# A change to a kernel

A Trainium2 kernel in raw Bass. Each change is traced through the code before it is run; then its result is given, and at the end why.

## The inputs

From the reference program:

~~~python
D_MODEL = 1024
BATCH = 1
SEQ = 1024
DEPTH = 1
N_Q_HEADS = 8
N_KV_HEADS = 2
HEAD_DIM = 64
GQA_GROUP = N_Q_HEADS // N_KV_HEADS
ATTN_WIDTH = N_Q_HEADS * HEAD_DIM
KV_WIDTH = N_KV_HEADS * HEAD_DIM
WINDOW = 128
BLOCK = 128
N_BUCKETS = 32
MAX_DISTANCE = 128
POOL_WINDOWS = (2, 4, 8, 16)
N_POOL_GROUPS = len(POOL_WINDOWS)
POOL_WIDTH = D_MODEL // 2
POOL_GROUP_DIM = POOL_WIDTH // N_POOL_GROUPS
MIX_WIDTH = ATTN_WIDTH + POOL_WIDTH
IN_WIDTH = ATTN_WIDTH + 2 * KV_WIDTH + POOL_WIDTH
D_FF = 2816
MACARON_WEIGHT = 0.5
PLE_DIM = 256
EPS = 1e-6
NEG_INF = -1e30
kernel_name = "hybrid_swa_sink_pool_macaron_ple"
_drawn_inputs = setup_inputs
def setup_inputs(seed: int = 0) -> dict:
    key = jax.random.key(seed)
    ks = jax.random.split(key, 24)
    f32 = jnp.float32
    def nrm(k, shape, scale):
        return jax.random.normal(k, shape, f32) * scale
    def gain(k, shape):
        return 1.0 + 0.05 * jax.random.normal(k, shape, f32)
    L = DEPTH
    return {
        "x": nrm(ks[0], (BATCH, SEQ, D_MODEL), 1.0),
        "p": nrm(ks[1], (DEPTH, BATCH, SEQ, PLE_DIM), 1.0),
        "ffn1_norm": gain(ks[2], (L, D_MODEL)),
        "ffn1_w_gu": nrm(ks[3], (L, D_MODEL, 2 * D_FF), D_MODEL ** -0.5),
        "ffn1_w_down": nrm(ks[4], (L, D_FF, D_MODEL), D_FF ** -0.5),
        "mix_norm": gain(ks[5], (L, D_MODEL)),
        "w_in": nrm(ks[6], (L, D_MODEL, IN_WIDTH), D_MODEL ** -0.5),
        "q_norm": gain(ks[7], (L, HEAD_DIM)),
        "k_norm": gain(ks[8], (L, HEAD_DIM)),
        "rel_bias": nrm(ks[9], (N_BUCKETS, N_Q_HEADS), 0.5),
        "sinks": nrm(ks[10], (L, N_Q_HEADS), 1.0),
        "pool_w": nrm(ks[11], (L, N_POOL_GROUPS, POOL_GROUP_DIM, POOL_GROUP_DIM), POOL_GROUP_DIM ** -0.5),
        "pool_scale": gain(ks[12], (L, POOL_WIDTH)),
        "w_out": nrm(ks[13], (L, MIX_WIDTH, D_MODEL), MIX_WIDTH ** -0.5),
        "ffn2_norm": gain(ks[14], (L, D_MODEL)),
        "ffn2_w_gu": nrm(ks[15], (L, D_MODEL, 2 * D_FF), D_MODEL ** -0.5),
        "ffn2_w_down": nrm(ks[16], (L, D_FF, D_MODEL), D_FF ** -0.5),
        "ple_norm": gain(ks[17], (L, D_MODEL)),
        "ple_w_gate": nrm(ks[18], (L, D_MODEL, D_MODEL), D_MODEL ** -0.5),
        "ple_b_gate": nrm(ks[19], (L, D_MODEL), 0.02),
        "ple_w_proj": nrm(ks[20], (L, PLE_DIM, D_MODEL), PLE_DIM ** -0.5),
        "ple_post_norm": gain(ks[21], (L, D_MODEL)),
    }
def setup_inputs(seed=0):
    import zlib
    import numpy as np
    out = dict(_drawn_inputs(seed))
    spreads = {}
    factors = {'ffn1_norm': 2.8,
     'q_norm': 8.0,
     'k_norm': 8.0,
     'sinks': 178.351,
     'ffn2_norm': 3.611,
     'ple_norm': 25.298,
     'ple_b_gate': 62.304,
     'ple_post_norm': 9.432,
     'rel_bias': 3.211,
     'pool_scale': 4.248}
    for name, (base, spread) in spreads.items():
        noise = np.random.default_rng([zlib.crc32(name.encode()), seed]).standard_normal(out[name].shape)
        drawn = base * np.exp(spread * noise) if base else spread * noise
        out[name] = __import__('jax').numpy.asarray(drawn.astype(out[name].dtype))
    for name, factor in factors.items():
        out[name] = (out[name] * factor).astype(out[name].dtype)
    return out
~~~

## The kernel

This version passes the check below. Parts that the changes do not touch are left out, as marked.

~~~python
import math
from contextlib import ExitStack
import numpy as np
import concourse.bass as bass
from concourse import mybir
F32 = mybir.dt.float32
F32R = mybir.dt.float32r
ACT = mybir.ActivationFunctionType
ALU = mybir.AluOpType
P = 128
D_MODEL = 1024
SEQ = 1024
N_Q_HEADS = 8
N_KV_HEADS = 2
HEAD_DIM = 64
ATTN_WIDTH = N_Q_HEADS * HEAD_DIM
N_BUCKETS = 32
# ... lines 18 to 23 stand in the diff
EPS = 1e-6
NEG_INF = -1e30
# ... lines 26 to 29 left out
NB = SEQ // P
HB = NB // 2
HPK = N_Q_HEADS // N_KV_HEADS
NG = len(POOL_WINDOWS)
HALO = max(POOL_WINDOWS)
# ... lines 35 to 47 stand in the diff
N_MIXU = 2 * N_IN + 2 * KT
U_POOLW, U_MIX = 0, 1
U_GATE = U_MIX + N_MIXU
SLOTS = 4
# ... lines 52 to 54 left out
PRODUCTS = 7
# ... lines 56 to 67 left out
TR = 10
# ... lines 69 to 71 left out
STEPS = PRODUCTS * FH
# ... lines 73 to 76 left out
LAST = [(0, 1), (1, 3), (3, 5), (5, 7)]
# ... lines 78 to 102 left out
def mix_plan():
    def win(a, what, i=0):
        return ("win", a, what, i)
    plan = [win(0, "k"), win(0, "v"), ("qks", 0, "k", 0), ("qkn", 0, "k", 0), win(0, "q", 0), ("norm", 3)]
# ... lines 107 to 111 left out
    order = [win(0, "q", t) for t in range(1, HPK)] + [win(0, "u", g) for g in range(NG)] + [win(1, "k")]
    tiles = [0, 1, 1, 1, 2, 2, 2, 0]
# ... lines 114 to 130 stand in the diff
        plan += [("qks", 1, "k", 0)] if u == 0 else []
        plan += pooling(u)
        if u:
            plan.append(("pv", u - 1))
        plan.append(("probs", u))
    plan += [win(1, "u", NG - 1), ("pv", NB - 1)]
# ... lines 137 to 170 left out
UNIT_PART = {P1: ("p", 0), P2: ("p", 1), Q6: ("a", 0), Q4: ("a", 1), Q7: ("b", 0), Q5: ("b", 1)}
def gate_part(s, j):
    if s == Q3:
        return GATE_UNITS.index(("c", j // 2)), j % 2
    kind, half = UNIT_PART[s]
    return GATE_UNITS.index((kind, j)), half
UNIT_READ = [max(n for n, x in enumerate(GATE_SEQ) if gate_part(*x)[0] == m) + 1 for m in range(len(GATE_UNITS))]
GATE_OUT = [(0, 2 * j) for j in range(GQ)] + [(1, 2 * j) for j in range(GQ)]
GATE_OUT += [(1, 2 * j + 1) for j in range(GQ)] + [(0, 2 * j + 1) for j in range(GQ)]
LAST_OUT = 4 * GQ - 1
# ... lines 181 to 219 left out
def program(nc, xT, pT, units, gu, wd, poolw, small, const, onehot, rel, band_row, band, hl, e_dram, actc, wdc, x1, out):
    with ExitStack() as ctx:
# ... lines 222 to 225 left out
        def place(name, shape, at, dt=F32):
            assert base <= at and at + size_of(shape) <= limit, (name, at, limit)
            return nc.alloc_sbuf_tensor_at(name, list(shape), dt, offset=at)
        KB = 1024
        r0 = base
        s_at = r0 + 32 * KB
        r2 = s_at + 112 * KB
# ... lines 233 to 235 left out
        def keep(name, shape):
            at = misc[0]
            misc[0] += -(-size_of(shape) // 32) * 32
            return place(name, shape, at)
# ... lines 240 to 246 stand in the diff
        w2 = [place(f"w2_{i}", (P, HALF), block_at(i, 0)) for i in (0, 1)]
        w3 = [place(f"w3_{i}", (P, HALF), block_at(2 + i, 0)) for i in (0, 1)]
# ... lines 249 to 267 left out
                return half_tile((h_hi[0], c_hi) if parts == "hi" else (h_lo[0], c_lo), i, k)
# ... lines 269 to 281 left out
        def t_at(i):
            return r2 + 16 * KB + 4 * KB * i
# ... lines 284 to 303 left out
        q_sb = place("q_sb", (P, HPK, SEQ), r2)
        ub_at = r2 + 16 * KB
        ub = place("ub", (P, NG, UB), ub_at)
# ... lines 307 to 320 stand in the diff
        k_sb = place("k_sb", (P, SEQ), r2 + 52 * KB)
        v_sb = place("v_sb", (P, NB, P), r2 + 56 * KB)
        d_hi = place("d_hi", (P, HALF), r2 + 60 * KB, F32R)
        d_lo = place("d_lo", (P, HALF), r2 + 62 * KB, F32R)
# ... lines 325 to 329 left out
        pj_raw = [place(f"pj_raw{i}", (P, UNIT), t_at(t_slot(FIRST + i))) for i in (0, 1)]
        pj_lo = [place(f"pj_lo{i}", (P, UNIT), t_at(t_slot(FIRST + i)), F32R) for i in (0, 1)]
        def pj_part(i):
            return i // 2, slice(i % 2 * 4 * P, (i % 2 + 1) * 4 * P)
# ... lines 334 to 340 stand in the diff
        gs_hi = {Q7: place("gq7_hi", (P, KH, HALF), r2 + 16 * KB, F32R), Q6: place("gq6_hi", (P, KH, HALF), r2 + 32 * KB, F32R),
                 Q5: place("gq5_hi", (P, KH, HALF), ab, F32R), Q3: place("gq3_hi", (P, KH, HALF), ab + 8 * KB, F32R)}
        gs_lo = {Q7: place("gq7_lo", (P, KH, HALF), r2 + 24 * KB, F32R), Q6: place("gq6_lo", (P, KH, HALF), r2 + 56 * KB, F32R),
# ... lines 344 to 363 left out
            return hf[nrm - 6][:, k, :] if nrm >= 6 else hn[k % 2][:, :]
# ... lines 365 to 371 stand in the diff
            return slice(a * HALF, (a + 1) * HALF)
# ... lines 373 to 378 left out
        bank = [ctx.enter_context(nc.psum_tensor(f"bank{i}", [P, 512], F32)) for i in range(8)]
        main_bank = bank[0:2]
        proj_bank, band_bank = bank[0:4], bank[4]
        score_bank, probsT_bank, pv_bank, sum_bank = bank[2:4], bank[4:6], bank[6], bank[7]
# ... lines 383 to 400 left out
        def sem(name):
            return ctx.enter_context(nc.semaphore(name))
        small_in, const_in, oh_in, rel_in = sem("small_in"), sem("const_in"), sem("oh_in"), sem("rel_in")
# ... lines 404 to 410 left out
        p_in, p_rounded, p_split = [sem(f"p_in{i}") for i in range(3)], sem("p_rounded"), sem("p_split")
# ... lines 412 to 418 stand in the diff
        e_moved = [sem(f"e_moved{i}") for i in range(NET)]
# ... lines 420 to 436 left out
        dn_rounded, dn_split, dn_made, dp_made = sem("dn_rounded"), sem("dn_split"), sem("dn_made"), sem("dp_made")
        w2d_made, x_step, res_added = sem("w2d_made"), sem("x_step"), sem("res_added")
        blk_made, qk_rounded, qk_split = sem("blk_made"), sem("qk_rounded"), sem("qk_split")
# ... lines 440 to 448 stand in the diff
        freed_sem = {"e": e_copied, "act": main_copied, "lo": pool_split, "res": res_added}
        def copied(step):
            kind, value = FREED[MAIN_AT[step]]
            assert kind == "act"
# ... lines 453 to 501 left out
        def step_done(ph, i):
            return dn_count(ph, i // FH, i % FH)
# ... lines 504 to 521 left out
        def _(sp):
# ... lines 523 to 620 left out
            def ffn(ph, first_units):
# ... lines 622 to 624 left out
                for q in range(1, QUADS):
# ... lines 626 to 644 left out
                    if ph == 0 and q == BAND_QUAD:
                        sp.wait_ge(band_row_out, 16)
                        sp.dma_start(band, band_row.unsqueeze(1).to_broadcast([N_Q_HEADS, P, SKEW])).then_inc(band_out, 16)
# ... lines 648 to 653 left out
                for i in range(RING, STEPS):
# ... lines 655 to 674 left out
                        unit_load(first_units.pop(0))
                    if i == 4 * FH:
# ... lines 677 to 685 stand in the diff
                        for a in (0, 1):
                            sp.wait_ge(re_out[a], 16)
# ... lines 688 to 712 left out
                elif n == 7:
                    quad_load(0, 1)
# ... lines 715 to 720 stand in the diff
                    sp.wait_ge(scores_made, 2 * NB)
                    quad_load(1, 0)
# ... lines 723 to 752 left out
        def _(pool):
            steps = [0]
            def link(ins):
                steps[0] += 1
                ins.then_inc(pool_step, 1)
                pool.wait_ge(pool_step, steps[0])
            def pool_input(a, g):
# ... lines 760 to 764 left out
                while reach < w:
                    lo = 2 * reach - 1
# ... lines 767 to 779 left out
                pool.tensor_scalar(u[:, 0:HALO], u[:, HALF:UB], 1.0, 1.0, ALU.mult, ALU.mult).then_inc(pool_in, 1)
            def down_weights(ph):
                blocks = [wdr[:, b // 2, (b % 2) * 2 * P:(b % 2 + 1) * 2 * P] for b in range(4)]
                for c in range(N_WD):
# ... lines 784 to 790 left out
                    for i, (to, one, two) in enumerate([(0, 0, 1), (1, 1, 3), (3, 0, 3), (2, 3, 2)]):
                        pool.tensor_tensor(blocks[to], blocks[one], blocks[two], ALU.add).then_inc(wd_made, 1)
# ... lines 793 to 800 stand in the diff
            link(pool.memset(ub[:, :, 0:HALO], 0.0))
            for step in PLAN:
                if step[0] == "prep":
                    pool_input(*step[1:])
                elif step[0] == "win" and step[2] in ("k", "q") and QKS_AT[step[1:]] < N_PARTS:
# ... lines 806 to 808 left out
                    pool.tensor_tensor(qs_lo[j % 2][:, :], qb[j % 2][:, :], plain(qs_hi[j % 2][:, :]),
                                       ALU.subtract).then_inc(qk_split, 1)
# ... lines 811 to 813 left out
        def _(pe):
# ... lines 815 to 818 left out
            def wait_sum_bank(use):
                i = BANK7_AT[use]
                if i:
                    kind, *which = BANK7[i - 1]
                    done = {"norm": std_made, "qks": qk_std, "vt": v_copied}[kind]
                    pe.wait_ge(done, (QKS_AT[tuple(which)] if kind == "qks" else which[0]) + 1)
# ... lines 825 to 833 left out
            def norm_sum(nrm):
# ... lines 835 to 839 left out
                pe.matmul(norm_bank(nrm)[:, :], ones, acc[nrm % 2][:, :], start=True, stop=True).then_inc(sum_made, 1)
            def e_sums(a):
# ... lines 842 to 844 left out
                pe.matmul(bank[4 + a][:, :], ones, e_root[a][:, :], start=True, stop=True).then_inc(e_sum, 1)
            def terms(ps, s, a, ks, nrm=None, start=True, stop=True):
                for k in ks:
# ... lines 848 to 850 left out
                    last = three(ps[:, :], w_hi[s][:, c], w_lo[s][:, c], h_hi[a][:, k, :], h_lo[a][:, k, :],
# ... lines 852 to 855 left out
            def wait_first_bank(ph, q, u, a):
                b = CONV_BANK[CONV_AT[(q, u, a)]]
                if ph == 0:
                    if b < len(proj_bank):
                        pe.wait_ge(e_copied, 2 * KT - len(proj_bank) + b + 1)
                    elif b == 4:
                        pe.wait_ge(band_copied, 1)
                elif b < 2:
                    pe.wait_ge(res_added, RES_FFN + RES_MIX - 1 + b)
                elif b < 4:
# ... lines 866 to 871 stand in the diff
                    pe.wait_ge(std_made, 4 * ph + 2)
            def first_product(ph, n):
# ... lines 874 to 876 left out
                for k in range(KT):
# ... lines 878 to 882 left out
                    last = three(ps[:, :], t_hi[i][:, c], t_lo[i][:, c], operand("hi", ("h", a, k)),
# ... lines 884 to 886 left out
                last.then_inc(gu_made, 1)
# ... lines 888 to 915 left out
            def product(ph, q, s):
# ... lines 917 to 920 left out
                for kk in range(KH):
# ... lines 922 to 924 left out
                    last = three(ps[:, :], t_hi[i][:, c], t_lo[i][:, c], s_hi(s, kk), s_lo(s, kk),
                                 kk == 0 and s not in (P2, Q3), kk == KH - 1, s in (P2, Q3))
                last.then_inc(gu_made, 1)
            def down(ph):
                for i in range(STEPS):
# ... lines 930 to 932 left out
                    for d in range(KH):
# ... lines 934 to 955 left out
                        last = three(bank2_of(s, d)[:, :], dn_hi[slot][:, c], dn_lo[slot][:, c],
                                     dn_hi[slot][:, 0:HALF], dn_lo[slot][:, 0:HALF],
                                     k == 0 and s not in (P2, Q3), k == FH - 1, s in (P2, Q3))
                        if k == FH - 1 or d == KH - 1:
                            last.then_inc(dn_made, 1)
# ... lines 961 to 976 left out
            for a in (0, 1):
                for d in range(KT):
# ... lines 979 to 982 left out
                    for k in range(PT_TILES):
                        if d == 0:
                            pe.wait_ge(p_split, (k if a == 0 else PT_TILES) + 1)
                        c = slice((j * PT_TILES + k) * P, (j * PT_TILES + k + 1) * P)
                        last = three(proj_bank[n % len(proj_bank)][:, :], pj_hi[s][:, c], pj_lo[s][:, c],
                                     p_hi[:, k, tok(a)], p_lo[:, k, tok(a)], k == 0, k == PT_TILES - 1)
                    last.then_inc(main_made, 1)
                    if n == 6:
                        pe.wait_ge(const_in, 16)
# ... lines 992 to 998 stand in the diff
                b = u // 2
                pe.wait_ge(probsT_copied, u + 1)
# ... lines 1001 to 1012 stand in the diff
                kind = step[0]
# ... lines 1014 to 1034 left out
                elif kind == "vt":
                    pe.wait_ge(main_copied, copied(("win", step[1], "v", 0)))
                    wait_sum_bank(step)
                    for j in range(HB):
                        c = slice(j * P, (j + 1) * P)
                        last = pe.transpose(sum_bank[:, c], vT[:, c], ident)
                    last.then_inc(v_turned, 1)
                elif kind == "scores":
                    u = step[1]
                    b, off = u // 2, (P if u < 2 else 0)
                    if u == 0:
                        pe.wait_ge(res_added, RES_FFN)
                    pe.wait_ge(qk_normed, QKS_AT[(b // HB, "q", HPK - 1)] + 1)
                    if u:
                        pe.wait_ge(scores_biased, HPK * u)
                    for j in (0, 2, 1, 3):
                        kv, h = round_head(u, j)
                        p0, c = kv * HEAD_DIM, (j % 2) * 2 * P
                        last = pe.matmul(score_bank[j // 2][:, c + off:c + 2 * P],
                                         q_sb[p0:p0 + HEAD_DIM, h, b * P:(b + 1) * P],
                                         k_sb[p0:p0 + HEAD_DIM, max(b - 1, 0) * P:(b + 1) * P], start=True, stop=True)
# ... lines 1056 to 1069 stand in the diff
                        pv(step[1])
                elif kind == "pool":
# ... lines 1072 to 1089 left out
                elif kind == "wout":
                    n, m, a = MAIN_AT[step], MIXU_AT[step], step[1]
                    pe.wait_ge(attn_split, NB * (a + 1))
                    if a and step[2] < 2:
                        terms(main_bank[n % 2], m % SLOTS, a, range(HPK), start=False).then_inc(main_made, 1)
# ... lines 1095 to 1122 left out
            for n, (s, j) in enumerate(GATE_SEQ):
                m, half = gate_part(s, j)
                pe.wait_ge(*unit_ready(U_GATE + m))
                wait_gate_bank(s, j)
                for kk in range(KH):
# ... lines 1128 to 1135 left out
                    hi, lo = gate_operand(s, kk)
                    last = three(gate_bank(s, j)[:, :], w_hi[m % SLOTS][:, c], w_lo[m % SLOTS][:, c], hi, lo,
# ... lines 1138 to 1142 left out
        def _(act):
# ... lines 1144 to 1226 left out
            def down(ph):
                na, nb = 4 * ph + 2, 4 * ph + 3
                r = res_base(ph)
                for i in range(EARLY, STEPS):
# ... lines 1231 to 1246 left out
                    if ph == 0 and i == E_STD:
                        for a in (0, 1):
                            act.wait_ge(e_sum, a + 1)
                            act.activation(e_root[a][:, :], bank[4 + a][:, :], ACT.Sqrt, bias=col(C_EPS),
                                           scale=1.0 / D_MODEL).then_inc(e_std, 1)
# ... lines 1252 to 1306 left out
            def round_pj(i):
                s, c = pj_part(i)
                act.wait_ge(pj_in[i], 16)
                act.activation(pj_hi[s][:, c], pj_raw[s][:, c], ACT.Copy).then_inc(pj_rounded, 1)
            def e_tile(n):
# ... lines 1312 to 1314 left out
                act.activation(et[n % NET][:, :], proj_bank[n % len(proj_bank)][:, :], ACT.Copy).then_inc(e_copied, 1)
# ... lines 1316 to 1337 left out
                    round_s(0, "h", 0, n - KT)
            round_first(0, 3)
# ... lines 1340 to 1346 stand in the diff
                x_square(1, k)
            ffn(0)
            for step in PLAN:
                kind = step[0]
                if kind == "win":
# ... lines 1352 to 1354 left out
                    if what == "v":
                        if a:
                            act.wait_ge(v_turned, a)
                        act.activation(vT[:, :], ps, ACT.Copy).then_inc(main_copied, 1)
                    elif what == "u":
                        if a:
                            act.wait_ge(pool_in, i + 1)
                        act.activation(ub[:, i, HALO:UB], ps, ACT.Copy).then_inc(main_copied, 1)
                    else:
                        dst = k_sb[:, tok(a)] if what == "k" else q_sb[:, i, tok(a)]
                        j = QKS_AT[(a, what, i)]
                        act.activation(dst, ps, ACT.Copy).then_inc(main_copied, 1)
# ... lines 1367 to 1372 left out
                elif kind == "qks":
                    i, q = QKS_AT[step[1:]], step[2] == "q"
                    act.wait_ge(qk_sum, i + 1)
                    act.activation(qb[i % 2][:, :], sum_bank[:, :], ACT.Sqrt, bias=col(C_EPSQ if q else C_EPS),
                                   scale=1.0 if q else 1.0 / HEAD_DIM).then_inc(qk_std, 1)
                elif kind == "vt":
                    a = step[1]
                    act.wait_ge(v_turned, a + 1)
                    act.activation(v_sb[:, a * HB:(a + 1) * HB, :], sum_bank[:, :].rearrange("p (b c) -> p b c", b=HB),
                                   ACT.Copy).then_inc(v_copied, 1)
# ... lines 1383 to 1390 left out
                elif kind == "tprep":
# ... lines 1392 to 1414 stand in the diff
                    half, at, ps = values_of(u)
                    act.activation(h_hi[half][at], ps, ACT.Copy).then_inc(attn_rounded, 1)
                elif kind == "pool":
                    n, a, g = MAIN_AT[step], *step[1:]
                    act.wait_ge(main_made, n + 1)
                    act.activation(h_hi[a][:, HPK + g, :], main_bank[n % 2][:, :], ACT.Copy,
                                   scale=col(C_PSCALE + g)).then_inc(pool_rounded, 1)
# ... lines 1422 to 1429 left out
            def gate_copy(j):
                act.wait_ge(main_made, gate_count(P1, j))
                act.activation(gp[j][:, :], gate_bank(P1, j)[:, :], ACT.Copy).then_inc(main_copied, 1)
            def gate_sigmoid(n):
# ... lines 1434 to 1439 left out
                act.activation(gate_sig(n)[:, :], src, ACT.Sigmoid,
                               bias=col(C_BGATE + GATE_OUT[n][1])).then_inc(sig_made, 1)
            def gate_round(s):
                for kk in range(KH):
# ... lines 1444 to 1448 left out
                    act.activation(gs_hi[s][:, kk, :], gs_source(s, kk), ACT.Copy).then_inc(h_rounded, 1)
# ... lines 1450 to 1466 left out
            for c in (0, 1):
                t = slice(c * HALF // 2, (c + 1) * HALF // 2)
                act.wait_ge(gate_mixed, mixed_count("c12", GQ - 1) + c)
                act.activation(gate_sig(LAST_OUT)[:, t], gate_sig(LAST_OUT)[:, t], ACT.Sigmoid,
                               bias=col(C_BGATE + GATE_OUT[LAST_OUT][1])).then_inc(sig_made, 1)
        @block.vector
        def _(dve):
            steps = [0]
            def link(ins):
                steps[0] += 1
                ins.then_inc(dve_step, 1)
                dve.wait_ge(dve_step, steps[0])
# ... lines 1479 to 1510 left out
                dve.tensor_tensor(operand("lo", what), source(what), plain(operand("hi", what)), ALU.subtract).then_inc(s_split, 1)
# ... lines 1512 to 1711 left out
            def down(ph):
# ... lines 1713 to 1751 left out
                for i in range(EARLY, STEPS):
# ... lines 1753 to 1762 left out
                    elif j == J[Q5]:
                        if 1 <= e <= 2 * KH:
                            d, half = (e - 1) // 2, (e - 1) % 2
# ... lines 1766 to 1798 left out
            def ffn(ph):
                first_quads(ph)
                for q in range(2, QUADS):
# ... lines 1802 to 1808 stand in the diff
                dve.tensor_copy(p_hi[at], p_raw[at]).then_inc(p_rounded, 1)
                dve.wait_ge(p_rounded, i + 1)
                dve.tensor_tensor(p_lo[at], p_raw[at], plain(p_hi[at]), ALU.subtract).then_inc(p_split, 1)
            def split_pj(i):
                s, c = pj_part(i)
                dve.wait_ge(pj_rounded, i + 1)
                dve.tensor_tensor(pj_lo[s][:, c], pj_raw[s][:, c], plain(pj_hi[s][:, c]), ALU.subtract).then_inc(pj_split, 1)
# ... lines 1816 to 1819 left out
            split_pj(3)
            for k in range(1, KT):
# ... lines 1822 to 1827 stand in the diff
            for k in range(KT + 1):
                s_tile(0, 0, k)
            split_first(0, 2)
            split_first(0, 3)
            for k in range(1, KT):
                accumulate(1, k)
# ... lines 1834 to 1840 stand in the diff
                kind = step[0]
                if kind == "norm":
# ... lines 1843 to 1852 left out
                elif kind == "qkn":
# ... lines 1854 to 1856 left out
                    link(dve.reciprocal(qb[j % 2][:, :], qb[j % 2][:, :]))
                    t = k_sb[:, tok(a)] if what == "k" else q_sb[:, i, tok(a)]
                    dve.scalar_tensor_tensor(t, t, col(C_KN if what == "k" else C_QN), qb[j % 2][:, :],
# ... lines 1860 to 1890 stand in the diff
                    dve.wait_ge(pool_rounded, POOLS.index((a, g)) + 1)
                    dve.scalar_tensor_tensor(h_lo[a][:, HPK + g, :], main_bank[n % 2][:, :], col(C_PSCALE + g),
                                             plain(h_hi[a][:, HPK + g, :]), ALU.mult, ALU.subtract).then_inc(pool_split, 1)
                elif kind == "wout":
# ... lines 1895 to 1899 left out
                    dve.tensor_tensor(x, x, main_bank[n % 2][:, :], ALU.add).then_inc(res_added, 1)
# ... lines 1901 to 1906 left out
            def gated_out(n):
# ... lines 1908 to 1911 left out
                dve.tensor_tensor(e, e, gate_sig(n)[:, :], ALU.mult).then_inc(gate_gated, 1)
                dve.wait_ge(gate_gated, n + 1)
                dve.tensor_tensor(x, x, e, ALU.add).then_inc(y_made, 1)
            def gate_split(s, kks):
                for kk in kks:
                    dve.wait_ge(h_rounded, gs_count(s, kk))
                    dve.tensor_tensor(gs_lo[s][:, kk, :], gs_source(s, kk), plain(gs_hi[s][:, kk, :]),
                                      ALU.subtract).then_inc(h_split, 1)
            def gate_w2(j):
                dve.wait_ge(main_made, gate_count(Q6, j))
                dve.tensor_tensor(gp[j][:, :], gate_bank(Q6, j)[:, :], gp[j][:, :], ALU.subtract).then_inc(gate_mixed, 1)
# ... lines 1923 to 1942 left out
            def gate_sum(s, kk):
                to, one, two, first = {Q7: (hf[0][:, kk, :], hf[1][:, kk, :], hf[0][:, kk, :], None),
# ... lines 1945 to 1988 left out
            for t in halves:
                dve.tensor_tensor(gp[GQ - 1][:, t], gate_bank(Q3, GQ - 1)[:, t], gp[GQ - 1][:, t],
                                  ALU.add).then_inc(gate_mixed, 1)
            for c, t in enumerate(halves):
                e, x = eg[:, LAST_OUT, t], x_sb[:, d, a * HALF + c * HALF // 2:a * HALF + (c + 1) * HALF // 2]
                dve.wait_ge(sig_made, LAST_OUT + c + 1)
                dve.tensor_tensor(e, e, gate_sig(LAST_OUT)[:, t], ALU.mult).then_inc(gate_gated, 1)
                dve.wait_ge(gate_gated, LAST_OUT + c + 1)
                dve.tensor_tensor(x, x, e, ALU.add).then_inc(y_made, 1)
def build(nc, xT, pT, units, gu, wd, poolw, small, const, onehot, rel, out):
    band_row = nc.dram_tensor("band_row", (N_Q_HEADS, SKEW), F32, kind="Internal").ap()
    hl = nc.dram_tensor("hl", (N_SPLIT, P, 2 * UNIT), F32, kind="Internal").ap()
    band = nc.dram_tensor("band", (N_Q_HEADS, P, SKEW), F32, kind="Internal").ap()
    e_dram = nc.dram_tensor("e_dram", (2, P, KT + 1, HALF), F32, kind="Internal").ap()
    actc = nc.dram_tensor("actc", (2, FH, P, PRODUCTS, HALF), F32, kind="Internal").ap()
    wdc = nc.dram_tensor("wdc", (2, FH, 2, P, 4, HALF // 2), F32, kind="Internal").ap()
# ... lines 2005 to 2028 stand in the diff
    return tiles[QUAD_F]
# ... lines 2030 to 2034 left out
def kernel(x, p, ffn1_norm, ffn1_w_gu, ffn1_w_down, mix_norm, w_in, q_norm, k_norm,
# ... lines 2036 to 2046 left out
    proj = np.asarray(ple_w_proj)[0].reshape(PT_TILES, P, 2, KT // 2, P).transpose(2, 1, 3, 0, 4).reshape(2, P, UNIT)
    units = np.concatenate([proj, pack_square(w_in), pack_square(w_out), pack_square(np.asarray(ple_w_gate)[0])])
    gate_up = np.stack([pack_gate_up(np.asarray(w)[0]) for w in (ffn1_w_gu, ffn2_w_gu)])
    down = np.stack([pack_down(np.asarray(w)[0]) for w in (ffn1_w_down, ffn2_w_down)])
    def by_partition(v):
# ... lines 2052 to 2059 stand in the diff
        np.broadcast_to(np.asarray(sinks).reshape(-1)[rounds], (P, N_Q_HEADS)), eps], axis=1)
    arrays = {
        "xT": f(np.asarray(x)[0].T), "pT": f(np.asarray(p)[0, 0].T), "units": f(units), "gu": f(gate_up), "wd": f(down),
        "poolw": f(np.asarray(pool_w)[0].transpose(1, 0, 2).reshape(P, NG * P)), "small": f(small),
        "const": constants(), "onehot": onehots(), "rel": f(np.asarray(rel_bias)[:, rounds]),
# ... lines 2065 to 2072 left out
~~~

## The check

Each version is built for the chip and then run in the instruction-level simulator with its race detector on. The run must end, and the outputs must be finite and agree with the reference within bounds. A version can fail by a data race, a semaphore race, a deadlock, NaN or inf, wrong values, a read of memory that it has not written, or a refusal by the build. The simulator fills memory that was never written with NaN and refuses most reads of bytes that still belong to an earlier tile.

## Change 1, to the kernel above

~~~diff
--- before.py
+++ after.py
@@ -18,6 +18,7 @@
 MAX_DISTANCE = 128
 POOL_WINDOWS = (2, 4, 8, 16)
 WINDOW = 128
+assert WINDOW == P
 D_FF = 2816
 PLE_DIM = 256
 MACARON_WEIGHT = 0.5
@@ -35,13 +36,16 @@
 FT = D_FF // P
 FH = FT // 2
 UNIT = KT * P
-SKEW = 3 * P
+SKEW = 2 * P
 C_G = {"ffn1": 0, "mix": 8, "ffn2": 16, "ple": 24, "post": 32}
 C_BGATE, C_PSCALE, C_QN, C_KN, C_SINK, C_EPS, C_EPSQ = 40, 48, 52, 53, 54, 62, 63
-N_SMALL = 64
+C_FAR = 64
+N_SMALL = 65
 C_GAIN = [C_G["ffn1"], C_G["mix"], C_G["ffn2"], C_G["ple"]]
 K_ID, K_ONES, K_BLK, K_RC = 0, P, 2 * P, 3 * P
 N_CONST = K_RC + NG * HALO
+K_AHEAD, K_BEHIND = N_CONST, N_CONST + P
+N_CONST_IN = N_CONST + 2 * P
 W_PROJ, W_IN, N_IN = 0, 2, 10
 W_OUT = W_IN + N_IN
 W_GATE = W_OUT + KT
@@ -114,17 +118,18 @@
     for j, step in enumerate(order):
         plan.append(step)
         plan += [("qks", 0, "q", j), ("qkn", 0, "q", j)] if j < HPK else [("vt", 0)] if j == HPK else []
+        plan += [("vd", 0)] if j == HPK + 1 else []
         plan += [("tile", 3, k) for k in range(sum(tiles[:j]), sum(tiles[:j + 1])) if k <= KT]
         if step == win(0, "u", 0):
             plan.append(("prep", 0, 0))
     fill = [win(1, "v"), win(1, "u", 0), win(1, "q", 0), win(1, "u", 1), win(1, "q", 1), win(1, "q", 2),
             win(1, "q", 3), win(1, "u", 2)]
-    ready = {2: [("vt", 1)], 3: [("qks", 1, "q", 0)], 5: [("qks", 1, "q", 1)], 6: [("qks", 1, "q", 2)],
+    ready = {2: [("vt", 1)], 3: [("vd", 1)], 4: [("qks", 1, "q", 0)], 5: [("qks", 1, "q", 1)], 6: [("qks", 1, "q", 2)],
              7: [("qks", 1, "q", 3)]}
     for u in range(NB):
         plan.append(("scores", u))
         plan += split_pool(u)
-        plan += [("qkn", 1, "k", 0)] if u == 1 else []
+        plan += [("qkn", 1, "k", 0)] if u == 2 else []
         for step in ready.get(u, []):
             plan += [step, ("qkn", *step[1:])] if step[0] == "qks" else [step]
         plan.append(fill[u])
@@ -240,7 +245,7 @@
         small_sb = keep("small_sb", (P, N_SMALL))
         const_sb = keep("const_sb", (P, N_CONST))
         stats = keep("stats", (P, 6, HPK))
-        rel_sb = keep("rel_sb", (N_BUCKETS + 1, N_Q_HEADS))
+        rel_sb = keep("rel_sb", (N_BUCKETS, N_Q_HEADS))
         x_sb = place("x_sb", (P, KT, SEQ), r0)
         def block_at(k, a):
             return r0 + 4 * KB * k + 2 * KB * a
@@ -307,14 +312,17 @@
         win_a = place("win_a", (P, UB), ub_at + 4 * NG * UB)
         win_b = place("win_b", (P, UB), ub_at + 4 * (NG + 1) * UB)
         probs_at = ub_at + 4 * (NG + 2) * UB
-        probs = place("probs", (P, HPK, 2 * P), probs_at)
+        probs = place("probs", (P, HPK, P), probs_at)
+        ahead = place("ahead", (P, P), probs_at + 2 * KB)
         probsT = place("probsT", (P, 2, HPK * P), probs_at + 4 * KB)
         qb_at = probs_at + 8 * KB
         assert qb_at + 2 * KB <= r2 + 40 * KB
         qb = [place("qb0", (P, HALF), qb_at), place("qb1", (P, HALF), g0_at[0])]
         pw_hi = place("pw_hi", (P, NG * P), r2 + 40 * KB, F32R)
         pw_lo = place("pw_lo", (P, NG * P), r2 + 42 * KB, F32R)
-        bias = place("bias", (P, N_Q_HEADS, 2 * P), r2 + 44 * KB)
+        bias = place("bias", (P, N_Q_HEADS, P), r2 + 44 * KB)
+        v_apart = place("v_apart", (P, NB - 1, P), r2 + 48 * KB)
+        behind = place("behind", (P, P), r2 + 48 * KB + 512 * (NB - 1))
         qs_hi = [place("qs_hi0", (P, HALF), cb + 38 * KB, F32R), place("qs_hi1", (P, HALF), cb + 32 * KB, F32R)]
         qs_lo = [place("qs_lo0", (P, HALF), qb_at, F32R), place("qs_lo1", (P, HALF), g0_at[0], F32R)]
         blk_r = place("blk_r", (P, P), extra_at + 2 * KB, F32R)
@@ -334,7 +342,7 @@
         et = [place(f"et{i}", (P, HALF), cb + 2 * KB * i) for i in range(NET)]
         warm = place("warm", (P, HALF), cb + 32 * KB)
         gband = place("gband", (N_Q_HEADS, SKEW), cb + 24 * KB)
-        oh_sb = place("oh_sb", (N_BUCKETS + 1, SKEW), t_at(TR))
+        oh_sb = place("oh_sb", (N_BUCKETS, SKEW), t_at(TR))
         e_part = [place("e_acc", (P, HALF), acc_at[1]), place("e_part", (P, HALF), rstd_at[1])]
         e_root = [place(f"e_root{a}", (P, HALF), bb + 2 * KB * a) for a in (0, 1)]
         hf = [place("h0_f", (P, KT, HALF), r2 + 40 * KB), place("h1_f", (P, KT, HALF), r2)]
@@ -365,7 +373,7 @@
         ident = const_sb[:, K_ID:K_ID + P]
         ones = const_sb[:, K_ONES:K_ONES + P]
         blockones = const_sb[:, K_BLK:K_BLK + P]
-        NEGM, SM, ES, DEN, RCP, MX = range(6)
+        NEGM, ES, DEN, RCP = range(4)
         def col(c):
             return small_sb[:, c:c + 1]
         def tok(a):
@@ -412,7 +420,7 @@
         warm_set = sem("warm_set")
         e_back, e_square, e_added, e_parted = (sem(n) for n in ("e_back", "e_square", "e_added", "e_parted"))
         e_root_in, e_sum, e_std, e_rstd = (sem(n) for n in ("e_root_in", "e_sum", "e_std", "e_rstd"))
-        rel_one, band_made, band_copied = sem("rel_one"), sem("band_made"), sem("band_copied")
+        band_made, band_copied = sem("band_made"), sem("band_copied")
         band_row_out, band_out = sem("band_row_out"), sem("band_out")
         bias_in = sem("bias_in")
         e_copied = sem("e_copied")
@@ -440,9 +448,10 @@
         qk_square, qk_sum, qk_std, qk_normed = sem("qk_square"), sem("qk_sum"), sem("qk_std"), sem("qk_normed")
         v_turned, v_copied = sem("v_turned"), sem("v_copied")
         pool_in, pool_rounded, pool_split = sem("pool_in"), sem("pool_rounded"), sem("pool_split")
-        scores_made, scores_biased, max_made, exp_made = sem("scores_made"), sem("scores_biased"), sem("max_made"), sem("exp_made")
+        scores_made, scores_biased, exp_made = sem("scores_made"), sem("scores_biased"), sem("exp_made")
         probs_normed, probs_turned = sem("probs_normed"), sem("probs_turned")
-        probsT_copied = sem("probsT_copied")
+        probsT_copied, probsT_masked = sem("probsT_copied"), sem("probsT_masked")
+        scores_folded, v_parted = sem("scores_folded"), sem("v_parted")
         pv_made, attn_rounded, attn_split = sem("pv_made"), sem("attn_rounded"), sem("attn_split")
         dve_step, pool_step = sem("dve_step"), sem("pool_step")
         y_made, y_out = sem("y_made"), sem("y_out")
@@ -677,9 +686,10 @@
                         if ph == 0:
                             sp.wait_ge(x_step, ph * XS + 3 * KH)
                             skewed = bass.AP(tensor=band.tensor, offset=P - 1,
-                                             ap=[[SKEW - 1, P], [P * SKEW, N_Q_HEADS], [1, 2 * P]])
+                                             ap=[[SKEW - 1, P], [P * SKEW, N_Q_HEADS], [1, P]])
                             sp.wait_ge(band_out, 16)
                             sp.dma_start(bias[:, :, :], skewed).then_inc(bias_in, 16)
+                            sp.dma_start(behind[:, :], const[:, K_BEHIND:K_BEHIND + P]).then_inc(bias_in, 16)
                     if ph == 1 and i == E_FIRST - 1:
                         for j in range(NET):
                             sp.wait_ge(e_moved[j], 16 * (2 * KT // NET))
@@ -715,6 +725,8 @@
             sp.wait_ge(band_copied, 1)
             sp.dma_start(band_row, gband[:, :]).then_inc(band_row_out, 16)
             ffn(0, list(range(U_POOLW, U_MIX + SLOTS)))
+            sp.wait_ge(dn_made, step_done(0, STEPS - 1))
+            sp.dma_start(ahead[:, :], const[:, K_AHEAD:K_AHEAD + P]).then_inc(bias_in, 16)
             for m in range(SLOTS, N_MIXU):
                 unit_load(U_MIX + m)
                 if MIXU[m] == ("wout", 1, 1):
@@ -793,8 +805,8 @@
                         pool.wait_ge(wd_made, 4 * n + i + 1)
                     pool.dma_start(wdc[ph, c // 2, c % 2].rearrange("p (i b) n -> p i (b n)", b=2), wdr[:, :, 0:HALF]).then_inc(wd_out, 16)
             pool.dma_start(small_sb[:, :], small).then_inc(small_in, 16)
-            pool.dma_start(const_sb[:, :], const).then_inc(const_in, 16)
-            pool.dma_start(rel_sb[0:N_BUCKETS, :], rel).then_inc(rel_in, 16)
+            pool.dma_start(const_sb[:, :], const[:, 0:N_CONST]).then_inc(const_in, 16)
+            pool.dma_start(rel_sb[:, :], rel).then_inc(rel_in, 16)
             pool.dma_start(oh_sb[:, :], onehot).then_inc(oh_in, 16)
             down_weights(0)
             pool.wait_ge(dn_made, step_done(0, STEPS - 1))
@@ -866,6 +878,7 @@
                     pe.wait_ge(scores_biased, 2 * NB * HPK)
                 elif b < 6:
                     pe.wait_ge(probsT_copied, 2 * NB)
+                    pe.wait_ge(probsT_masked, 2 * NB - 2)
                 elif b == 6:
                     pe.wait_ge(attn_split, 2 * NB)
                 if b == 7:
@@ -992,7 +1005,6 @@
                         norm_sum(0)
             pe.wait_ge(oh_in, 16)
             pe.wait_ge(rel_in, 16)
-            pe.wait_ge(rel_one, 1)
             pe.matmul(band_bank[0:N_Q_HEADS, 0:SKEW], rel_sb[:, :], oh_sb[:, :], start=True, stop=True).then_inc(band_made, 1)
             ffn(0)
             def pv(u):
@@ -1001,12 +1013,18 @@
                 pe.wait_ge(v_copied, b // HB + 1)
                 if u:
                     pe.wait_ge(attn_split, u)
-                kbs = (1,) if b == 0 else (0, 1)
-                for kb in kbs:
+                if b:
+                    pe.wait_ge(probsT_masked, u - 1)
+                    pe.wait_ge(v_parted, 1 if b < HB else 2)
+                for kv in range(N_KV_HEADS):
+                    d = slice(kv * HEAD_DIM, (kv + 1) * HEAD_DIM)
+                    last = pe.matmul(pv_bank[d, 0:2 * P], v_sb[:, b, d], probsT[:, 0, kv * 2 * P:(kv + 1) * 2 * P],
+                                     start=True, stop=b == 0)
+                if b:
                     for kv in range(N_KV_HEADS):
                         d = slice(kv * HEAD_DIM, (kv + 1) * HEAD_DIM)
-                        last = pe.matmul(pv_bank[d, 0:2 * P], v_sb[:, b - 1 + kb, d],
-                                         probsT[:, kb, kv * 2 * P:(kv + 1) * 2 * P], start=kb == kbs[0], stop=kb == 1)
+                        last = pe.matmul(pv_bank[d, 0:2 * P], v_apart[:, b - 1, d],
+                                         probsT[:, 1, kv * 2 * P:(kv + 1) * 2 * P], start=False, stop=True)
                 last.then_inc(pv_made, 1)
             seen = set()
             for step in PLAN:
@@ -1056,14 +1074,14 @@
                     last.then_inc(scores_made, 1)
                 elif kind == "probs":
                     u = step[1]
-                    if u:
-                        pe.wait_ge(probsT_copied, u)
+                    if u >= 2:
+                        pe.wait_ge(probsT_copied, u - 1)
+                    if u >= 4:
+                        pe.wait_ge(probsT_masked, u - 3)
                     for h in range(HPK):
                         if h % 2 == 0:
                             pe.wait_ge(probs_normed, HPK * u + h + 2)
-                        for kb in ((1,) if u < 2 else (0, 1)):
-                            last = pe.transpose(probsT_bank[kb][:, h * P:(h + 1) * P],
-                                                probs[:, h, kb * P:(kb + 1) * P], ident)
+                        last = pe.transpose(probsT_bank[u % 2][:, h * P:(h + 1) * P], probs[:, h, :], ident)
                     last.then_inc(probs_turned, 1)
                 elif kind == "pv":
                     if step[1] < 2 * NB - 1:
@@ -1340,7 +1358,7 @@
             act.wait_ge(const_in, 16)
             act.activation(blk_r[:, :], blockones, ACT.Copy).then_inc(blk_made, 1)
             act.wait_ge(band_made, 1)
-            act.activation(gband[:, :], band_bank[0:N_Q_HEADS, 0:SKEW], ACT.Copy).then_inc(band_copied, 1)
+            act.activation(gband[:, :], band_bank[0:N_Q_HEADS, 0:SKEW], ACT.Copy, scale=-1.0).then_inc(band_copied, 1)
             for k in range(KT):
                 if k < FIRST - 4:
                     round_first(0, k + 4)
@@ -1392,23 +1410,21 @@
                     round_first(1, T_ITEMS[step[1]])
                 elif kind == "scores":
                     u = step[1]
-                    off = P if u < 2 else 0
                     for pair in (0, 1):
-                        two = slice(2 * pair, 2 * pair + 2)
-                        act.wait_ge(max_made, 2 * u + pair + 1)
-                        act.activation(stats[:, ES, two], stats[:, SM, two], ACT.Exp)
+                        act.wait_ge(scores_biased, HPK * u + 2 * pair + 2)
                         for h in (2 * pair, 2 * pair + 1):
-                            last = act.activation(probs[:, h, off:], probs[:, h, off:], ACT.Exp, bias=stats[:, NEGM, h:h + 1],
-                                                  accum_out=stats[:, DEN, h:h + 1])
+                            act.activation(probs[:, h, :], probs[:, h, :], ACT.Exp, bias=stats[:, NEGM, h:h + 1],
+                                           scale=-1.0, accum_out=stats[:, DEN, h:h + 1])
+                        for h in (2 * pair, 2 * pair + 1):
+                            last = act.activation(stats[:, ES, h:h + 1], col(C_SINK + u % 2 * HPK + h), ACT.Exp,
+                                                  bias=stats[:, NEGM, h:h + 1], scale=-1.0)
                         last.then_inc(exp_made, 1)
                 elif kind == "probs":
                     u = step[1]
                     act.wait_ge(probs_turned, u + 1)
                     if u:
                         act.wait_ge(pv_made, u)
-                    for kb in ((1,) if u < 2 else (0, 1)):
-                        last = act.activation(probsT[:, kb, :], probsT_bank[kb][:, :], ACT.Copy)
-                    last.then_inc(probsT_copied, 1)
+                    act.activation(probsT[:, 0, :], probsT_bank[u % 2][:, :], ACT.Copy).then_inc(probsT_copied, 1)
                 elif kind == "pv":
                     u = step[1]
                     act.wait_ge(pv_made, u + 1)
@@ -1802,7 +1818,6 @@
                     quad(ph, q)
                 down(ph)
             dve.memset(warm[:, :], 1.0).then_inc(warm_set, 1)
-            dve.memset(rel_sb[N_BUCKETS:N_BUCKETS + 1, :], 1.0).then_inc(rel_one, 1)
             def split_p(i):
                 at = (slice(0, P), i, tok(0)) if i < PT_TILES else (slice(0, P), slice(0, PT_TILES), tok(1))
                 dve.wait_ge(p_in[i], 16)
@@ -1822,6 +1837,8 @@
                 accumulate(0, k)
             split_p(2)
             dve.wait_ge(small_in, 16)
+            signs = small_sb[:, C_KN:C_SINK + N_Q_HEADS]
+            link(dve.tensor_scalar(signs, signs, -1.0, None, ALU.mult))
             reciprocal(0)
             split_first(0, 0)
             split_first(0, 1)
@@ -1834,7 +1851,7 @@
                 if k < 5:
                     split_first(0, k + 3)
             ffn(0)
-            dve.wait_ge(bias_in, 16)
+            dve.wait_ge(bias_in, 48)
             for a in (0, 1):
                 dve.wait_ge(re_out[a], 16)
             for step in PLAN:
@@ -1860,31 +1877,47 @@
                                              ALU.mult, ALU.mult).then_inc(qk_normed, 1)
                 elif kind == "scores":
                     u = step[1]
-                    off = P if u < 2 else 0
                     dve.wait_ge(scores_made, u + 1)
                     for pair in (0, 1):
+                        blocks = score_bank[pair][:, :].rearrange("p (h k) -> p h k", h=2)
+                        far = col(C_FAR).unsqueeze(2).to_broadcast([P, 2, P])
+                        dve.copy_predicated(blocks[:, :, P:2 * P],
+                                            ahead[:, :].bitcast(mybir.dt.int32).unsqueeze(1).to_broadcast([P, 2, P]),
+                                            blocks[:, :, 0:P] if u >= 2 else far).then_inc(scores_folded, 1)
+                    for pair in (0, 1):
+                        dve.wait_ge(scores_folded, 2 * u + pair + 1)
                         for h in (2 * pair, 2 * pair + 1):
                             c, hh = (h % 2) * 2 * P, u % 2 * HPK + h
-                            dve.tensor_tensor_reduce(probs[:, h, off:], score_bank[h // 2][:, c + off:c + 2 * P],
-                                                     bias[:, hh, off:], 1.0, col(C_SINK + hh), ALU.add, ALU.max,
-                                                     stats[:, MX, h:h + 1]).then_inc(scores_biased, 1)
-                        two, c = slice(2 * pair, 2 * pair + 2), C_SINK + u % 2 * HPK + 2 * pair
-                        dve.wait_ge(scores_biased, HPK * u + 2 * pair + 2)
-                        link(dve.tensor_scalar(stats[:, NEGM, two], stats[:, MX, two], -1.0, None, ALU.mult))
-                        dve.tensor_tensor(stats[:, SM, two], stats[:, NEGM, two], small_sb[:, c:c + 2], ALU.add).then_inc(max_made, 1)
+                            dve.tensor_tensor_reduce(probs[:, h, :], score_bank[h // 2][:, c + P:c + 2 * P],
+                                                     bias[:, hh, :], 1.0, col(C_SINK + hh), ALU.add, ALU.min,
+                                                     stats[:, NEGM, h:h + 1]).then_inc(scores_biased, 1)
                     for pair in (0, 1):
                         two = slice(2 * pair, 2 * pair + 2)
                         dve.wait_ge(exp_made, 2 * u + pair + 1)
                         link(dve.tensor_tensor(stats[:, RCP, two], stats[:, DEN, two], stats[:, ES, two], ALU.add))
                         link(dve.reciprocal(stats[:, RCP, two], stats[:, RCP, two]))
                         for h in (2 * pair, 2 * pair + 1):
-                            dve.tensor_scalar(probs[:, h, off:], probs[:, h, off:], stats[:, RCP, h:h + 1], None,
+                            dve.tensor_scalar(probs[:, h, :], probs[:, h, :], stats[:, RCP, h:h + 1], None,
                                               ALU.mult).then_inc(probs_normed, 1)
                 elif kind == "pv":
                     u = step[1]
                     half, at, ps = values_of(u)
                     dve.wait_ge(attn_rounded, u + 1)
                     dve.tensor_tensor(h_lo[half][at], ps, plain(h_hi[half][at]), ALU.subtract).then_inc(attn_split, 1)
+                elif kind == "probs":
+                    u = step[1]
+                    if u >= 2:
+                        dve.wait_ge(probs_turned, u + 1)
+                        dve.wait_ge(pv_made, u)
+                        dve.tensor_tensor(probsT[:, 1, :].rearrange("p (h q) -> p h q", h=HPK),
+                                          probsT_bank[u % 2][:, :].rearrange("p (h q) -> p h q", h=HPK),
+                                          behind[:, :].unsqueeze(1).to_broadcast([P, HPK, P]), ALU.mult).then_inc(probsT_masked, 1)
+                elif kind == "vd":
+                    a = step[1]
+                    lo, hi = (0, HB - 1) if a == 0 else (HB - 1, NB - 1)
+                    dve.wait_ge(v_copied, a + 1)
+                    dve.tensor_tensor(v_apart[:, lo:hi, :], v_sb[:, lo:hi, :], v_sb[:, lo + 1:hi + 1, :],
+                                      ALU.subtract).then_inc(v_parted, 1)
                 elif kind == "psplit":
                     a, g = step[1:]
                     n = MAIN_AT[("pool", a, g)]
@@ -2005,24 +2038,23 @@
     x1 = nc.dram_tensor("x1", (D_MODEL, SEQ), F32, kind="Internal").ap()
     program(nc, xT, pT, units, gu, wd, poolw, small, const, onehot, rel, band_row, band, hl, e_dram, actc, wdc, x1, out)
 def constants():
-    c = np.zeros((P, N_CONST), np.float32)
+    c = np.zeros((P, N_CONST_IN), np.float32)
     c[:, K_ID:K_ID + P] = np.eye(P)
     c[:, K_ONES:K_ONES + P] = 1.0
     c[:, K_BLK:K_BLK + P] = np.kron(np.eye(P // HEAD_DIM), np.ones((HEAD_DIM, HEAD_DIM)))
     for g, w in enumerate(POOL_WINDOWS):
         c[:, K_RC + g * HALO:K_RC + (g + 1) * HALO] = 1.0 / np.minimum(np.arange(HALO) + 1, w)
+    c[:, K_AHEAD:K_AHEAD + P] = np.triu(np.ones((P, P)), 1)
+    c[:, K_BEHIND:K_BEHIND + P] = np.tril(np.ones((P, P)), -1)
     return c
 def onehots():
-    oh = np.zeros((N_BUCKETS + 1, SKEW), np.float32)
+    oh = np.zeros((N_BUCKETS, SKEW), np.float32)
     half = N_BUCKETS // 2
     for i in range(SKEW):
-        n = 2 * P - 1 - i
-        if 0 <= n < WINDOW:
-            b = n if n < half else min(N_BUCKETS - 1, half + int(
-                math.log(n / half) / math.log(MAX_DISTANCE / half) * (N_BUCKETS - half) + 1e-9))
-            oh[b, i] = 1.0
-        else:
-            oh[N_BUCKETS, i] = NEG_INF
+        n = (P - 1 - i) % WINDOW
+        b = n if n < half else min(N_BUCKETS - 1, half + int(
+            math.log(n / half) / math.log(MAX_DISTANCE / half) * (N_BUCKETS - half) + 1e-9))
+        oh[b, i] = 1.0
     return oh
 def pack_gate_up(w):
     tiles = w.reshape(KT, P, 2, FT, P).transpose(3, 1, 2, 0, 4).reshape(FT, P, 2 * UNIT)
@@ -2052,8 +2084,8 @@
         return np.asarray(v)[0].reshape(-1, P).T
     def twice(v):
         return np.tile(np.asarray(v)[0], P // HEAD_DIM)[:, None]
-    eps = np.zeros((P, 2), np.float32)
-    eps[:, 0], eps[:, 1] = EPS, EPS * HEAD_DIM
+    eps = np.zeros((P, 3), np.float32)
+    eps[:, 0], eps[:, 1], eps[:, 2] = EPS, EPS * HEAD_DIM, -NEG_INF
     small = np.concatenate([
         by_partition(ffn1_norm), by_partition(mix_norm), by_partition(ffn2_norm), by_partition(ple_norm),
         by_partition(ple_post_norm), by_partition(ple_b_gate), by_partition(pool_scale), twice(q_norm), twice(k_norm),
~~~

### Trace

1. Hunks in order.
- Constants: `SKEW` 384 to 256, `C_FAR = 64`, `N_SMALL = 65`, `K_AHEAD`/`K_BEHIND` columns of `const`.
- Plan: new `("vd", a)` steps; `qks 1 q 0` moves from u=3 to u=4, `qkn 1 k` from u=1 to u=2.
- SBUF: `rel_sb` and `oh_sb` lose a row; `probs` and `bias` halve; `ahead`, `v_apart`, `behind` are new.
- `stats` indices shrink to 0..3.
- Semaphores: `rel_one`, `max_made` go; `probsT_masked`, `scores_folded`, `v_parted` come.
- SP: `skewed` narrows; two more DMAs increment `bias_in`.
- Pool: the slices of the `const` and `rel` loads.
- PE: `pv` and `probs` rewritten, with `probsT_bank[u % 2]`.
- ACT: negated `gband`, Exp with `scale=-1.0`, a single `probsT` copy.
- DVE: `signs`, the fold, min instead of max, the mask, `vd`.
- Host: tables and `eps`.

2. Space. `probs` is 4*128*4 = 2 KiB and `ahead` sits at `probs_at + 2 KB`, 512 B, below `probsT` at +4 KB. `bias` is 8*128*4 = 4 KiB, r2+44K to r2+48K; `v_apart` is 7*512 = 3584 B from r2+48K; `behind` ends exactly at r2+52K, where `k_sb` begins. All lie inside the old `probs` and `bias`.

3. Are the signs consistent? `signs` covers columns 53..61, `C_KN` and the eight sinks; `C_EPS` at 62 is outside. Scores become -s, `gband` is negated, and the sink seed is -sink. `ALU.min` gives NEGM = -max. Exp of `-1*probs + NEGM` is exp(s + b - max), and ES is exp(sink - max). Every argument is at most 0, and far holds +1e30, whose Exp is 0. The negation is linked after `small_in`; ACT reads the sinks only behind `scores_biased`. Closed.

4. Is the folded bias right? The DMA reads element P-1-q+k of row q, so n = (P-1-i) % 128 = (q-k) mod 128. For q=0, k=127, i=254 is below 256 and n = 1, the distance to key 127 of the previous block. `triu(.,1)` picks k>q in [q,k]; `tril(.,-1)` picks the same pairs in [k,q]. Correct.

5. Is the value product right? The sum is p·v[b] over all k plus the masked p·(v[b-1]-v[b]). `vd 0` makes rows 0..2 from v 0..3, `vd 1` rows 3..6 from v 3..7. `pv` at b=4 reads row 3 and waits `v_parted` 2; b=3 reads row 2 with 1. For b=0 the far entries are zero. The two kv groups start in different quadrants (partitions 0-63 and 64-127), so by the Trainium skill's PSUM page one `first_mm` does not clear the other's bits. Closed.

6. `copy_predicated` operands: for u>=2 the mask is SBUF and the data PSUM, one PSUM tensor input, within the Vector rule on that page. For u<2 mask and far are both SBUF from partition 0. The output is fp32 PSUM. The unwritten left columns are not read for u<2. The reduce waits `scores_folded` 2u+pair+1.

7. Who writes the masks before the first read? Three DMAs give `bias_in` 48 and DVE waits 48, which only all three reach. `ahead` is loaded after `dn_made` reaches the last step of the first FFN, the wait that Pool also makes before its memset of `ub`. `behind` follows the same waits as `bias`. Nothing later on SP is needed for that `dn_made`, so no cycle appears.

8. Counts. u=2: DVE masks after `probs_turned` 3 and `pv_made` 2; `pv(2)` waits `probsT_masked` 1. u=4: PE reuses bank 4 after `probsT_copied` 3 (units 0..2) and masked 1 (unit 2). u=15: copied 14, masked 12, which is unit 13. The end wait is 14 = 2*NB-2. u=0 now takes bank 4 instead of 5; the `res_added` wait in scores 0 stands before it on PE. `pv(u-1)` precedes `probs(u)` in the plan, so `pv_made` u is reachable.

9. ACT and stats: ACT waits `scores_biased` HPK*u + 2*pair + 2 before it reads NEGM, and DVE waits `exp_made` 2u+2 before unit u+1 writes NEGM, so the removed `max_made` leaves no gap. The last ES activation increments; the earlier Exp and its accumulator are ahead of it in ACT's FIFO.

10. Plan moves: fill[2] is `win(1,"q",0)`, before `qks` at u=4; `vt 1` at u=2 precedes `vd 1` at u=3. Queries of the second half are first used at u=8. The handling of "vd" in engines with left-out branches is not printed.

11. ACT and DVE on one bank: for u>=2 ACT copies `probsT_bank[u % 2][:, :]` after `probs_turned` u+1 and `pv_made` u, and DVE reads the same bank after the same two values. Does anything order them? No printed wait does. The bytes are only read, and the destinations `probsT[:, 0]` and `probsT[:, 1]` are disjoint, so no data value depends on the order. The PSUM page nevertheless counts ScalarE-read against VectorE-read on one bank and quadrant as a collision on the chip. Whether this check reports two reads is not shown; it stays the open risk.

12. Late reuse: `v_apart` and `behind` are read until `pv(15)` and the mask of unit 15, later than `bias` used to be. The next writer of r2+48K to r2+52K and its wait are in left-out lines; the printed `quad_load(1, 0)` gives no address. No fault can be claimed there.

13. Weighing: arithmetic, counts and first writes all close. The riskiest new access is the paired read of `probsT_bank[u % 2]`; both reads are covered against PE by `probsT_copied` and `probsT_masked`, but not against each other. A bank conflict is the leading failure, and a pass remains somewhat more likely since two reads alter no data.

Verdict before the run: it passes the check (chance of passing: 62 in 100).

### Result

The version failed with a data race.

~~~text
PsumBankConflict: PSUM bank conflict (core 0): DVE READ(bank4) and the earlier Activation READ(bank4) both use PSUM bank 4, partitions 0-31, and nothing orders them: the earlier instruction is Activation instruction #506 and engine DVE is only synchronized with Activation instructions through #505.
Prior Instruction I-12166 : ACT Activation wait:S[pv_made]>=2 out=[dt.float32@probsT_155_set:[[1024, 128], [1, 512]]] in=[dt.float32@bank4_set:[[512, 128], [1, 512]], 0, 1, 0] func=ActivationFunctionType.Copy  update:S[probsT_copied]++1
Current Instruction I-15502 : DVE TensorTensor wait:S[pv_made]>=2 out=[dt.float32@probsT_155_set+512:[[1024, 128], [1, 512]]] in=[dt.float32@bank4_set:[[512, 128], [1, 512]], dt.float32@behind_162_set:[[128, 128], [0, 4], [1, 128]]] op=AluOpType.mult  update:S[probsT_masked]++1
~~~

## Trying a fix

Step 11 already found this fault. The message's earlier Activation read of bank 4 is #506, the `probsT[:, 0]` copy; its DVE read is the mask multiply. Both wait `pv_made` 2, and DVE is synchronized only through #505. The mask must wait for that copy.

~~~diff
--- before.py
+++ after.py
@@ -1909,4 +1909,5 @@
                     if u >= 2:
                         dve.wait_ge(probs_turned, u + 1)
+                        dve.wait_ge(probsT_copied, u + 1)
                         dve.wait_ge(pv_made, u)
                         dve.tensor_tensor(probsT[:, 1, :].rearrange("p (h q) -> p h q", h=HPK),
~~~

Count u + 1 of `probsT_copied` is unit u's own copy, so the two reads of one bank are ordered for every u from 2 to 15. That copy needs `probs_turned` and `pv_made`, never the mask of unit u, so no cycle appears. Bank reuse was already held by `probsT_masked`. The remaining risk is a hidden second fault, chiefly late reuse of `v_apart` and `behind` in left-out lines. Chance of passing: 80 in 100.

The patched version passed the check.

The run confirms that the pair was the only fault this check reports; the patched version was not run on a chip. The patch cures the fault: the mask now starts after ACT's copy of the same unit. The fold, the mask and the alternating banks of the change all stay. The kept `probs_turned` wait is now redundant, since that copy waits for the same count. The forecast's risk in left-out lines was a guess, and no fault showed there.

## Why change 1 failed

The deciding rule is in the PSUM page of the Trainium skill, and this check enforces it: two engines may not use one bank and quadrant unordered, two reads included. Before the change ACT alone read these banks in the `probs` steps, and `probsT_copied` kept PE away. On a chip, reads that overlap raise `PSUM_COLLISION` and mostly return wrong data, as that page measured.

The trace in hindsight. Step 11 found the exact pair, then went wrong in weighing it: "The bytes are only read, and the destinations `probsT[:, 0]` and `probsT[:, 1]` are disjoint, so no data value depends on the order." The page it cites says that colliding readers mostly get wrong data. Step 11 was right that the check's description does not show whether two reads are reported; the run shows that they are.

Step 13 carried the error on with "a pass remains somewhat more likely since two reads alter no data", ranking an unordered pair below a pass.

The counts in steps 2 and 8 recount correctly. Step 12 raised late reuse of `v_apart` and `behind`; that placement is unchanged in the patched version, which passed, so no fault was reported there.

To carry over. When a change lets a second engine read or write a PSUM bank and quadrant that another engine also uses, look for a chain of waits that orders the two accesses, two reads included; waiting for the same producer semaphore does not by itself order two readers.
